# Gated layer of dilated window attention and a chunked recurrent scan

A Trainium2 kernel in Tile, and a series of changes to it. Each change is traced through the code, then its result is given.

The kernel normalises and transposes the input into `hh` and `hl`, a high and a low part, so that each product with a weight is three float32r matmuls per k, accumulated in one PSUM tile. `swa` runs twelve head-and-group units of 16 steps each, projects q, k and v, and interleaves attention stages for earlier steps between the matmul groups. `cunits` then runs the remaining projections in blocks of 512 positions, and `hook` fires queued events (attention tail, inverse, scan, final weight loads) between matmuls. Weights arrive as raw float32 tiles by SP DMA and are split by ScalarE and either VectorE or GpSimd, and the last weights reuse the space of `hh` and `hl`. Semaphores and slot waits are derived from the traced reads and writes, so a reader is ordered only behind writers that stand earlier in the code.

## The inputs

The reference program's inputs, by name, type and shape:

~~~text
x: float32 [1, 2048, 1024]
norm_w: float32 [1, 1024]
w_in: float32 [1, 1024, 9224]
conv_w: float32 [1, 4, 1, 1536]
dn_a_log: float32 [1, 4]
dn_dt_bias: float32 [1, 4]
dn_norm_w: float32 [1, 128]
q_norm_w: float32 [1, 3, 128]
k_norm_w: float32 [1, 3, 128]
w_branch_dn: float32 [1, 512, 1024]
w_branch_swa: float32 [1, 512, 1024]
w_out: float32 [1, 1024, 1024]
~~~

## The kernel

This version passes the check below. Parts that the changes do not touch are left out, as marked.

~~~python
import numpy as np
from contextlib import ExitStack
import concourse.bass as bass
from concourse import mybir
F32 = mybir.dt.float32
F32R = mybir.dt.float32r
AF = mybir.ActivationFunctionType
ALU = mybir.AluOpType
PSUM = bass.MemoryType.PSUM
P = 128
T = 2048
D = 1024
KT = D // P
NB = 4
H = 4
G = 3
EPS = 1e-6
NEG = -1e30
SCALE = P ** -0.5
RECW = 704
R_KD, R_KT, R_LO, R_AT, R_QT, R_VS = 0, 128, 256, 320, 448, 576
NIN = 9224
AB_UNIT = (0, 2)
C_DN = 0
C_DNZ = 1536
C_AB = 2048
C_SQ = 2056
C_SK = C_SQ + 1536
C_SV = C_SK + 1536
C_SZ = C_SV + 1536
C_GT = C_SZ + 512
def dr(ap, off, dims):
    return bass.AP(tensor=ap.tensor, offset=ap.offset + off, ap=[list(d) for d in dims])
class Net:
    def __init__(self, ctx, tc, ins, out):
        self.ctx, self.tc, self.nc = ctx, tc, tc.nc
        self.i, self.out = ins, out
    def scratch(self, name, shape):
        return self.tc.dram_tile(shape, F32, name=name)
    def setup(self):
        tc, nc, ctx, i = self.tc, self.nc, self.ctx, self.i
        self.cp = cp = ctx.enter_context(tc.tile_pool(name="const", bufs=1))
        hp = ctx.enter_context(tc.tile_pool(name="hp", bufs=1))
        self.rawp = ctx.enter_context(tc.tile_pool(name="rawp", bufs=3))
        self.ps = ctx.enter_context(tc.tile_pool(name="ps", bufs=2, space=PSUM))
        self.hh = hp.tile([P, NB, KT, 512], F32R, name="hh")
        self.hl = hp.tile([P, NB, KT, 512], F32R, name="hl")
        self.hhf = self.hh.bitcast(F32)
        self.ident = cp.tile([P, P], F32, name="ident")
        self.mhalf = cp.tile([P, 8], F32, name="mhalf")
        nc.vector.memset(self.mhalf, -0.5)
        self.ab = cp.tile([P, 8, 16], F32, name="ab")
# ... lines 53 to 65 left out
        self.oscr = self.scratch("oscr", [T, G, H, 130])
    def split(self, raw, h, l, eng):
        self.nc.scalar.activation(h, raw, AF.Copy)
        eng.tensor_tensor(out=l, in0=raw, in1=h.bitcast(F32), op=ALU.subtract)
    def x_setup(self, xp):
        nc = self.nc
        self.xp = xp
        self.xt, self.xn = {}, {}
        self.x_load(0)
        self.nwb = xp.tile([P, D], F32, name="nwb", bufs=1)
        nc.sync.dma_start(self.nwb, dr(self.i["norm_w"], 0, [[0, P], [1, D]]))
        nc.sync.dma_start(self.ident, self.i["ident"])
        self.x_norm(0)
    def x_load(self, t):
        self.xt[t] = self.xp.tile([P, D], F32, name="xt", bufs=2)
        self.nc.sync.dma_start(self.xt[t], dr(self.i["x"], P * t * D, [[D, P], [1, D]]))
    def x_norm(self, t):
        nc = self.nc
        xt = self.xt.pop(t)
        st = self.xp.tile([P, 2], F32, name="xst", bufs=2)
        xn = self.xn[t] = self.xp.tile([P, D], F32, name="xn", bufs=2)
        nc.scalar.activation(xn, xt, AF.Square, accum_out=st[:, 0:1])
        nc.gpsimd.tensor_scalar(out=st[:, 0:1], in0=st[:, 0:1], scalar1=1.0 / D, scalar2=EPS,
                                op0=ALU.mult, op1=ALU.add)
        nc.gpsimd.tensor_tensor(out=st[:, 1:2], in0=st[:, 0:1], in1=self.mhalf[:, 0:1], op=ALU.pow)
        nc.vector.scalar_tensor_tensor(out=xn, in0=xt, scalar=st[:, 1:2], in1=self.nwb, op0=ALU.mult, op1=ALU.mult)
    def x_trans(self, t):
        nc = self.nc
        xn = self.xn.pop(t)
        n, c = t // 4, (t % 4) * P
        for half in range(2):
            pt = self.ps.tile([P, 512], F32, name="mm", bufs=3)
# ... lines 98 to 105 left out
    def swa_setup(self, sp):
        nc, i = self.nc, self.i
        self.sp = sp
        self.mask = sp.tile([P, 384], F32, name="mask", bufs=1)
        self.kq = sp.tile([P, 2, 3, P], F32R, name="kq", bufs=1)
        nc.vector.memset(self.kq[:, :, 0:2, :].bitcast(F32), 0.0)
        self.slot = 0
        self.rope = sp.tile([P, 16, 32], F32, name="rope", bufs=1)
        self.att = []
        self.att_next = 0
    def w384(self, wp, h, g, first=False):
        nc, i = self.nc, self.i
        if h == 0:
            self.wqk = self.sp.tile([P, 2, P], F32, name="wqk", bufs=1)
            nc.sync.dma_start(self.wqk[:, 0, :], dr(i["q_norm_w"], g * P, [[0, P], [1, P]]))
            nc.sync.dma_start(self.wqk[:, 1, :], dr(i["k_norm_w"], g * P, [[0, P], [1, P]]))
        wqk = self.wqk
        wh = wp[0].tile([P, KT, wp[1]], F32R, name="wh")
        wl = wp[0].tile([P, KT, wp[1]], F32R, name="wl")
        yield wh, wl, wqk
        if (h, g) == AB_UNIT:
            raw = self.rawp.tile([P, 4, P], F32, name="raw")[:, 0, 0:KT * 8].rearrange("p (k c) -> p k c", c=8)
            nc.sync.dma_start(raw, dr(i["w_in"], C_AB, [[NIN, P], [P * NIN, KT], [1, 8]]))
            self.split(raw, wh[:, :, 384:], wl[:, :, 384:], nc.gpsimd)
        for k in (0, 4):
            for j, c in enumerate((C_SQ, C_SK, C_SV)):
                raw = self.rawp.tile([P, 4, P], F32, name="raw")
                nc.sync.dma_start(raw, dr(i["w_in"], k * P * NIN + c + g * 512 + h * P,
                                          [[NIN, P], [P * NIN, 4], [1, P]]))
                self.split(raw, wh[:, k:k + 4, j * P:(j + 1) * P], wl[:, k:k + 4, j * P:(j + 1) * P],
                           nc.gpsimd if first and not k and j != 1 else nc.vector)
                yield
    def s_proj(self, s, ks):
        nc = self.nc
        if s["pr"] is None:
            s["pr"] = self.ps.tile([P, 512], F32, name="mm", bufs=3)
        pr, (wh, wl, _), t = s["pr"], s["w"], s["t"]
        cs = slice((t % 4) * P, (t % 4) * P + P)
        w = 392 if (s["h"], s["g"]) == AB_UNIT else 384
        for k in ks:
            a, b = self.hh[:, t // 4, k, cs], self.hl[:, t // 4, k, cs]
            nc.tensor.matmul(pr[:, :w], a, wh[:, k, :w], start=(k == 0), stop=False)
            nc.tensor.matmul(pr[:, :w], a, wl[:, k, :w], start=False, stop=False)
            nc.tensor.matmul(pr[:, :w], b, wh[:, k, :w], start=False, stop=(k == KT - 1))
    def s_norm(self, s):
        nc, sp, g, t = self.nc, self.sp, s["g"], s["t"]
        pr = s["pr"]
        st = sp.tile([P, 4], F32, name="st", bufs=2)
        if g:
            rec = sp.tile([P, 3, P], F32, name="rec", bufs=2)
            qk, v = rec[:, 0:2, :], rec[:, 2, :]
        else:
            qk = s["qk"] = sp.tile([P, 2, P], F32, name="qk", bufs=3)
            v = s["v"] = sp.tile([P, P], F32, name="v", bufs=6)
# ... lines 160 to 162 left out
        if (s["h"], g) == AB_UNIT:
            nc.vector.tensor_copy(self.ab[:, :, t], pr[:, 384:392])
        nc.gpsimd.tensor_scalar(out=st[:, 0:2], in0=st[:, 0:2], scalar1=1.0 / P, scalar2=EPS,
                                op0=ALU.mult, op1=ALU.add)
        nc.gpsimd.tensor_tensor(out=st[:, 2:4], in0=st[:, 0:2], in1=self.mhalf[:, 0:2], op=ALU.pow)
        for j in range(2):
            nc.vector.scalar_tensor_tensor(out=qk[:, j, :], in0=pr[:, j * P:(j + 1) * P], scalar=st[:, 2 + j:3 + j],
                                           in1=s["w"][2][:, j, :], op0=ALU.mult, op1=ALU.mult)
        rope = self.rope[:, t, :]
        t1 = sp.tile([P, 2, 2, 16], F32, name="t1", bufs=1)
        t2 = sp.tile([P, 2, 2, 16], F32, name="t2", bufs=1)
        x = qk[:, :, 0:32].rearrange("p a (b c) -> p a b c", c=16)
        cb = rope[:, 0:16].unsqueeze(1).unsqueeze(1).to_broadcast([P, 2, 2, 16])
        sb = rope[:, 16:32].unsqueeze(1).unsqueeze(1).to_broadcast([P, 2, 2, 16])
        nc.gpsimd.tensor_tensor(out=t1, in0=x, in1=cb, op=ALU.mult)
        nc.gpsimd.tensor_tensor(out=t2, in0=x, in1=sb, op=ALU.mult)
        nc.gpsimd.tensor_tensor(out=x[:, :, 0, :], in0=t1[:, :, 0, :], in1=t2[:, :, 1, :], op=ALU.subtract)
        nc.gpsimd.tensor_tensor(out=x[:, :, 1, :], in0=t1[:, :, 1, :], in1=t2[:, :, 0, :], op=ALU.add)
        if g:
            nc.sync.dma_start(dr(self.rscr[s["h"]][g - 1], t * P * 384, [[384, P], [1, 384]]),
                              rec.rearrange("p a c -> p (a c)"))
    def a_load(self, a):
        if a["g"]:
            g, u = a["g"], a["i"]
            off, st = (512 * (u % 4) + u // 4, 4) if g == 1 else (u, 16)
            src = self.rscr[a["h"]][g - 1]
            qk = a["qk"] = self.sp.tile([P, 2, P], F32, name="qk", bufs=3)
            v = a["v"] = self.sp.tile([P, P], F32, name="v", bufs=6)
            self.nc.sync.dma_start(qk.rearrange("p a c -> p (a c)"), dr(src, off * 384, [[st * 384, P], [1, 256]]))
            self.nc.sync.dma_start(v, dr(src, off * 384 + 256, [[st * 384, P], [1, P]]))
        else:
            a["qk"], a["v"] = a["s"]["qk"], a["s"]["v"]
    def a_trans(self, a):
        nc = self.nc
        pt = self.ps.tile([P, 512], F32, name="tp", bufs=2)
# ... lines 198 to 200 left out
        if a["g"] == 2:
            a["kqT"] = self.sp.tile([P, 2, P], F32, name="kqT", bufs=1)
# ... lines 203 to 207 left out
    def a_score(self, a):
        nc, sp, slot = self.nc, self.sp, a["slot"]
        lo, hi = a["span"] = (0, 256) if a["prev"] else (slot * P, slot * P + P)
        sc = self.ps.tile([P, 512], F32, name="sc", bufs=2)
# ... lines 212 to 218 left out
        ol = a["ol"] = sp.tile([P, 130], F32, name="ol", bufs=3)
# ... lines 220 to 223 left out
        p = a["p"] = sp.tile([P, 256], F32, name="p", bufs=2)
        nc.scalar.activation(p[:, lo:hi], sc[:, 256 + lo:256 + hi], AF.Exp, bias=ol[:, 128:129], scale=SCALE,
                             accum_out=ol[:, 129:130])
    def a_ptrans(self, a):
        nc, sp, (lo, hi) = self.nc, self.sp, a["span"]
        pt = self.ps.tile([P, 512], F32, name="tp", bufs=2)
        for c in range(lo, hi, P):
            nc.tensor.transpose(pt[:, c:c + P], a["p"][:, c:c + P], self.ident)
        pT = a["pT"] = sp.tile([P, 256], F32, name="pT", bufs=2)
        nc.scalar.activation(pT[:, lo:hi], pt[:, lo:hi], AF.Copy)
    def a_pv(self, a):
        nc, g, u, slot = self.nc, a["g"], a["i"], a["slot"]
        po = self.ps.tile([P, 512], F32, name="po", bufs=1)
        if a["prev"]:
            nc.tensor.matmul(po[:, :P], a["pT"][:, P - slot * P:256 - slot * P], a["prev"]["v"], start=True, stop=False)
        nc.tensor.matmul(po[:, :P], a["pT"][:, slot * P:slot * P + P], a["v"], start=not a["prev"], stop=True)
        ol = a["ol"]
        nc.vector.tensor_copy(ol[:, :P], po[:, :P])
        row = G * H * 130
        off, st = ((128 * u, 1), (512 * (u % 4) + u // 4, 4), (u, 16))[g]
        nc.sync.dma_start(dr(self.oscr, off * row + (g * H + a["h"]) * 130, [[st * row, P], [1, 130]]), ol)
    def att_add(self, s, step):
        g, h, t = s["g"], s["h"], s["t"]
        if g == 0:
            new = [(t, t > 0, step + 2)]
        elif t < 15:
            return
        else:
            new = [(u, g == 1 and u % 4 > 0, step + 3) for u in range(16)]
        for u, has, ready in new:
            at = max(ready, self.att[-1]["at"] + 1) if self.att else ready
            self.slot = 1 - self.slot
            self.att.append(dict(g=g, h=h, i=u, s=s, at=at, slot=self.slot, prev=self.att[-1] if has else None))
    def att_slots(self, step, which):
        for a in self.att:
            d = step - a["at"]
            if "qk" not in a and (d == 0 or (d == -2 and which == 0 and a["g"])):
                self.a_load(a)
            if which == 0 and d == 2:
                self.a_ptrans(a)
            elif which == 1 and d == 1:
                self.a_score(a)
            elif which == 2 and d == 2:
                self.a_pv(a)
            elif which == 2 and d == 0:
                self.a_trans(a)
        self.att = [a for a in self.att if step - a["at"] < 4]
    def swa(self, units, wps, xctx):
        nc = self.nc
        step = self.step
        nu = len(units)
        gen = self.w384(wps[0](), *units[0], first=True)
        w = {0: next(gen)}
        for _ in range(2):
            next(gen)
        self.x_load(1)
        nc.sync.dma_start(self.rope, self.i["rope"])
        nc.sync.dma_start(self.mask, self.i["mask"])
        self.x_trans(0)
        for _ in gen:
            pass
        self.x_norm(1)
        for u in range(nu):
            gen = None
            for t in range(16):
                if u == 0 and t + 2 < 16:
                    self.x_load(t + 2)
                s = dict(h=units[u][0], g=units[u][1], t=t, pr=None, w=w[u])
                self.s_proj(s, (0, 1))
                self.att_slots(step, 0)
                self.s_proj(s, (2, 3))
                self.att_slots(step, 1)
                if u == 0 and t < 15:
                    self.x_trans(t + 1)
                    if t < 14:
                        self.x_norm(t + 2)
                    else:
                        xctx.close()
                self.s_proj(s, (4, 5))
                self.att_slots(step, 2)
                self.s_proj(s, (6, 7))
                self.s_norm(s)
                self.att_add(s, step)
                if u + 1 < nu and t >= (14 if u == 0 else 6):
                    if gen is None:
                        gen = self.w384(wps[(u + 1) % 2](), *units[u + 1])
                        w[u + 1] = next(gen)
                    for _ in range(3 if u == 0 else 1):
                        next(gen, None)
                step += 1
        self.step = step
    def att_drain(self):
        while self.att:
            self.att_slots(self.step, 0)
            self.att_slots(self.step, 1)
            self.att_slots(self.step, 2)
            self.step += 1
    def at(self, delay, fn):
        self.ev.append((self.tick + delay, len(self.ev), fn))
    def hook(self):
        self.tick += 1
        while True:
            due = sorted([e for e in self.ev if e[0] <= self.tick], key=lambda e: e[:2])
            if not due:
                return
            self.ev.remove(due[0])
            due[0][2]()
    def att_background(self):
        def go(which):
            if not self.att:
                return
            self.att_slots(self.step, which)
            if which == 2:
                self.step += 1
            self.at(1, lambda: go((which + 1) % 3))
        self.at(1, lambda: go(0))
    def w128(self, c):
        wh = self.wp.tile([P, KT, P], F32R, name="wh1", bufs=2)
        wl = self.wp.tile([P, KT, P], F32R, name="wl1", bufs=2)
        nc = self.nc
        for k in (0, 4):
            raw = self.rawp.tile([P, 4, P], F32, name="raw")
            nc.sync.dma_start(raw, dr(self.i["w_in"], k * P * NIN + c, [[NIN, P], [P * NIN, 4], [1, P]]))
            self.split(raw, wh[:, k:k + 4, :], wl[:, k:k + 4, :], nc.gpsimd)
        return wh, wl
    def cunits(self, units, pre, tail):
        nc = self.nc
        w = self.w128(units[0][0])
        for u, (c, fn) in enumerate(units):
            if u in pre:
                pre[u]()
            wh, wl = w
            for n in range(NB):
                if u + 1 == len(units) and n == 2:
                    tail()
                pr = self.ps.tile([P, 512], F32, name="mm", bufs=3)
                for k in range(KT):
                    a, b = self.hh[:, n, k, :], self.hl[:, n, k, :]
                    nc.tensor.matmul(pr, wh[:, k, :], a, start=(k == 0), stop=False)
                    nc.tensor.matmul(pr, wh[:, k, :], b, start=False, stop=False)
                    nc.tensor.matmul(pr, wl[:, k, :], a, start=False, stop=(k == KT - 1))
                    if k % 2:
                        self.hook()
                fn(n, pr)
                if n == 0 and u + 1 < len(units):
                    w = self.w128(units[u + 1][0])
    def flush(self):
        while self.ev:
            self.hook()
    def dn_setup(self, wp, sm, dp):
        nc, i = self.nc, self.i
        self.wp, self.dp = wp, dp
        self.cw = sm.tile([P, 12, 4], F32, name="cw", bufs=1)
        for j in range(4):
            nc.sync.dma_start(self.cw[:, :, j], dr(i["conv_w"], j * 1536, [[1, P], [P, 12]]))
        self.cmask = sm.tile([P, P], F32, name="cmask", bufs=1)
        nc.sync.dma_start(self.cmask, i["cmask"])
        col = lambda n: sm.tile([P, 64], F32, name=n, bufs=1)
        self.beta, self.ngc, self.nlc, self.egc, self.ek, self.eglb = (
            col(n) for n in ("beta", "ngc", "nlc", "egc", "ek", "eglb"))
        self.nbr, self.ksn, self.vss, self.cq = (col(n) for n in ("nbr", "ksn", "vss", "cq"))
    def ab_math(self):
        nc, i, dp = self.nc, self.i, self.dp
        with self.tc.tile_pool(name="abp", bufs=1) as ap:
            tt = lambda n, w=P: ap.tile([64, w], F32, name=n)
            B, A = tt("B"), tt("A")
            pt = self.ps.tile([P, 512], F32, name="tp", bufs=2)
            for j, x in enumerate((B, A)):
                nc.tensor.transpose(pt[:64, j * P:(j + 1) * P], self.ab[:, j * 4:j * 4 + 4, :].rearrange("p h t -> p (h t)"),
                                    self.ident)
# ... lines 394 to 397 left out
            V = nc.vector
# ... lines 399 to 441 left out
            pt = self.ps.tile([P, 512], F32, name="tp", bufs=2)
# ... lines 443 to 448 left out
    def conv(self, n, ct, pr, dst):
        nc, dp = self.nc, self.dp
        xr = dp.tile([P, 515], F32, name="xr", bufs=2)
# ... lines 452 to 457 left out
        acc = dp.tile([P, 512], F32, name="acc", bufs=2)
# ... lines 459 to 464 left out
        nc.vector.scalar_tensor_tensor(out=dst, in0=dst, scalar=1.0, in1=acc, op0=ALU.add, op1=ALU.mult)
    def recput(self, n, h, col, width, src, parts=P):
        self.nc.sync.dma_start(dr(self.rec, n * 4 * P * H * RECW + h * RECW + col,
                                  [[H * RECW, parts], [P * H * RECW, 4], [1, width]]), src)
    def k_block(self, h, n, pr):
        nc, dp = self.nc, self.dp
        if n == 0:
            self.kT = dp.tile([P, T], F32, name="kT", bufs=1)
            self.E = dp.tile([P, 16, P], F32, name="E", bufs=1)
# ... lines 474 to 476 left out
        gcb = dp.tile([P, 2, 4, P], F32, name="gcb", bufs=1)
# ... lines 478 to 487 left out
        ss = dp.tile([P, 12], F32, name="ss", bufs=2)
        kd = dp.tile([P, 4, P], F32, name="st4", bufs=2)
        def pe(t0):
            pt = self.ps.tile([P, 512], F32, name="tp", bufs=2)
            for t in (t0, t0 + 1):
                nc.tensor.transpose(pt[:, (t - t0) * P:(t - t0 + 1) * P], kT[:, t * P:(t + 1) * P], self.ident)
            for t in (t0, t0 + 1):
                c = h * 16 + n * 4 + t
                a = pt[:, (t - t0) * P:(t - t0 + 1) * P]
                nc.scalar.activation(kd[:, t, :], a, AF.Square, accum_out=ss[:, t:t + 1])
                nc.scalar.activation(kd[:, t, :], a, AF.Identity, scale=self.ek[:, c:c + 1])
            if t0 == 2:
                fin()
        def fin():
            cs = slice(h * 16 + n * 4, h * 16 + n * 4 + 4)
            self.recput(n, h, R_KD, P, kd)
            G = nc.gpsimd
            G.tensor_scalar(out=ss[:, 0:4], in0=ss[:, 0:4], scalar1=4 * EPS, scalar2=None, op0=ALU.add)
            G.tensor_tensor(out=ss[:, 4:8], in0=ss[:, 0:4], in1=self.mhalf[:, 0:4], op=ALU.pow)
            G.tensor_tensor(out=ss[:, 8:12], in0=ss[:, 4:8], in1=self.beta[:, cs], op=ALU.mult)
            G.tensor_scalar(out=self.vss[:, cs], in0=ss[:, 8:12], scalar1=0.5, scalar2=None, op0=ALU.mult)
            G.tensor_tensor(out=ss[:, 8:12], in0=ss[:, 8:12], in1=ss[:, 4:8], op=ALU.mult)
            G.tensor_scalar(out=self.nbr[:, cs], in0=ss[:, 8:12], scalar1=-1.0, scalar2=None, op0=ALU.mult)
            G.tensor_tensor(out=self.ksn[:, cs], in0=self.nbr[:, cs], in1=self.egc[:, cs], op=ALU.mult)
        self.at(8, lambda: pe(0))
        self.at(9, lambda: pe(2))
    def q_block(self, h, n, pr):
        nc, dp = self.nc, self.dp
        qT = dp.tile([P, 512], F32, name="qT", bufs=2)
# ... lines 517 to 519 left out
        ss = dp.tile([P, 12], F32, name="ss", bufs=2)
        sq = dp.tile([P, P], F32, name="sq", bufs=1)
        kqh = dp.tile([P, 4, 2, P], F32R, name="kqh", bufs=1)
        kql = dp.tile([P, 4, 2, P], F32R, name="kql", bufs=1)
        la = dp.tile([P, 4, 2, P], F32, name="la", bufs=1)
# ... lines 525 to 529 left out
        def pe(t0):
            pt = self.ps.tile([P, 512], F32, name="tp", bufs=2)
            pk = self.ps.tile([P, 512], F32, name="sc", bufs=2)
# ... lines 533 to 544 left out
            if t0 == 2:
# ... lines 546 to 552 left out
                G = nc.gpsimd
# ... lines 554 to 558 left out
    def v_block(self, h, n, pr):
        nc, dp = self.nc, self.dp
        vT = dp.tile([P, 512], F32, name="qT", bufs=2)
        self.conv(n, 8 + h, pr, vT)
        vs = dp.tile([P, 4, P], F32, name="st4", bufs=2)
        def pe():
            pt = self.ps.tile([P, 512], F32, name="tp", bufs=2)
            for t in range(4):
                nc.tensor.transpose(pt[:, t * P:(t + 1) * P], vT[:, t * P:(t + 1) * P], self.ident)
            for t in range(4):
                c = h * 16 + n * 4 + t
                nc.scalar.activation(vs[:, t, :], pt[:, t * P:(t + 1) * P], AF.Identity, scale=self.vss[:, c:c + 1])
            self.recput(n, h, R_VS, P, vs)
        self.at(8, pe)
    def nb_out(self):
        nc = self.nc
        pt = self.ps.tile([P, 512], F32, name="tp", bufs=2)
        nc.tensor.transpose(pt[:64, :P], self.nbr, self.ident)
        t = self.dp.tile([64, P], F32, name="nbt", bufs=1)
        nc.vector.tensor_copy(t, pt[:64, :P])
        nc.sync.dma_start(dr(self.nbscr, 0, [[P, 64], [1, P]]), t)
    def inverse(self, ip, done):
        nc = self.nc
        M = ip.tile([P, 64, 64], F32, name="M", bufs=1)
        Z = ip.tile([P, 4096], F32, name="Z", bufs=1)
        nb = ip.tile([P, 64], F32, name="nb", bufs=1)
        nc.sync.dma_start(nb, dr(self.nbscr, 0, [[64, P], [1, 64]]))
        nc.sync.dma_start(Z, dr(self.lscr, 0, [[4096, P], [1, 4096]]))
        V = nc.vector
# ... lines 588 to 607 left out
    def scan(self, qp, done):
        nc = self.nc
        S = [qp.tile([P, P], F32, name=f"S{h}", bufs=1) for h in range(H)]
        for h in range(H):
            nc.gpsimd.memset(S[h], 0.0)
        vb = [qp.tile([P, H, P], F32, name=f"vb{j}", bufs=1) for j in range(2)]
        lo = [qp.tile([64, H, 64], F32, name=f"lo{j}", bufs=1) for j in range(2)]
        for j in range(2):
            nc.gpsimd.memset(vb[j], 0.0)
        t1 = [qp.tile([64, H, 64], F32, name=f"t1{j}", bufs=1) for j in range(2)]
        rec = {}
        def load(t):
            rec[t] = r = qp.tile([P, H, RECW], F32, name="rec", bufs=2)
            src = lambda col, w: dr(self.rec, t * P * H * RECW + col, [[H * RECW, P], [RECW, H], [1, w]])
            nc.sync.dma_start(r[:, :, 0:256], src(0, 256))
            nc.sync.dma_start(r[:, :, R_AT:RECW], src(R_AT, RECW - R_AT))
            nc.sync.dma_start(lo[t % 2],
                              dr(self.rec, t * P * H * RECW + R_LO, [[H * RECW, 64], [RECW, H], [1, 64]]))
            nc.sync.dma_start(t1[t % 2], dr(self.tscr, t * 2 * 4096, [[64, 64], [32 * 4096, H], [1, 64]]))
            for s in (0, 1):
                nc.sync.dma_start(vb[t % 2][s * 64:(s + 1) * 64, :, s * 64:(s + 1) * 64],
                                  dr(self.vscr, (t * 2 + s) * 4096, [[64, 64], [32 * 4096, H], [1, 64]]))
        def prep(t, half):
# ... lines 631 to 633 left out
            if half == 0:
                pz = self.ps.tile([P, 512], F32, name="sc", bufs=2)
                for h in range(H):
                    nc.tensor.matmul(pz[64:P, h * 64:h * 64 + 64], l[0:64, h, :], t1[t % 2][:, h, :], start=True, stop=True)
                z = self.zs = qp.tile([P, H, 64], F32, name="zs", bufs=1)
# ... lines 639 to 641 left out
            else:
                pz = self.ps.tile([P, 512], F32, name="sc", bufs=2)
# ... lines 644 to 647 left out
        def stage(t, g, st, x):
# ... lines 649 to 652 left out
            if st == 0:
                p1 = self.ps.tile([P, 512], F32, name="sc", bufs=2)
                qs = x["qs"] = qp.tile([P, 256], F32, name="qs", bufs=2)
                rr = x["r"] = qp.tile([P, 256], F32, name="rr", bufs=2)
# ... lines 657 to 665 left out
            elif st == 1:
                p2 = x["p2"] = self.ps.tile([P, 512], F32, name="tp", bufs=2)
                for j, h in enumerate(hs):
                    nc.tensor.matmul(p2[:, sl(j)], vb[t % 2][:, h, :], x["r"][:, sl(j)], start=True, stop=True)
                vn = x["vn"] = qp.tile([P, 256], F32, name="vn", bufs=2)
                nc.scalar.activation(vn, p2[:, :256], AF.Copy)
            elif st == 2:
                p4 = self.ps.tile([P, 512], F32, name="po", bufs=1)
# ... lines 674 to 683 left out
                os = qp.tile([P, 256], F32, name="os", bufs=2)
                ss = qp.tile([P, 8], F32, name="oss", bufs=2)
                for j, h in enumerate(hs):
                    nc.scalar.activation(os[:, sl(j)], o[:, sl(j)], AF.Square, accum_out=ss[:, j:j + 1])
                G = nc.gpsimd
# ... lines 689 to 693 left out
                G.tensor_tensor(out=ss[:, 6:8], in0=ss[:, 4:6], in1=cqv, op=ALU.mult)
                for j, h in enumerate(hs):
                    nc.vector.tensor_scalar(out=os[:, sl(j)], in0=o[:, sl(j)], scalar1=ss[:, 6 + j:7 + j], scalar2=None,
                                            op0=ALU.mult)
                nc.sync.dma_start(dr(self.odn, t * P * 512 + g * 256, [[512, P], [1, 256]]), os)
        load(0)
        load(1)
        xs = {}
        def go(t, st):
            for g in (0, 1):
                stage(t, g, st, xs.setdefault((t, g), {}))
            if st:
                prep(t + 1, st - 1)
            if st == 2:
                rec.pop(t)
                if t + 2 < 16:
                    load(t + 2)
                t, st = t + 1, -1
            if t < 16:
                self.at(1, lambda: go(t, st + 1))
            else:
                self.at(1, done)
        self.at(26, lambda: prep(0, 0))
        self.at(28, lambda: prep(0, 1))
        self.at(29, lambda: go(0, 0))
    def z_block(self, i, n, pr):
        nc = self.nc
        t = self.gp.tile([P, 512], F32, name="gt", bufs=2)
        nc.scalar.activation(t, pr, AF.Tanh, scale=0.5)
        nc.vector.scalar_tensor_tensor(out=t, in0=t, scalar=1.0, in1=pr, op0=ALU.add, op1=ALU.mult)
        nc.sync.dma_start(dr(self.zscr, i * P * T + n * 512, [[T, P], [1, 512]]), t)
    def g_block(self, i, n, pr):
        nc = self.nc
        t = self.gp.tile([P, 512], F32, name="gt", bufs=2)
        nc.scalar.activation(t, pr, AF.Tanh, scale=0.5)
        nc.sync.dma_start(dr(self.gscr, i * P * T + n * 512, [[T, P], [1, 512]]), t)
    def fin_setup(self, fp):
        nc, i = self.nc, self.i
        self.fp = fp
        self.dnw = fp.tile([P, 1], F32, name="dnw", bufs=1)
        nc.sync.dma_start(self.dnw, dr(i["dn_norm_w"], 0, [[1, P], [1, 1]]))
        nc.vector.tensor_scalar(out=self.dnw, in0=self.dnw, scalar1=0.5, scalar2=None, op0=ALU.mult)
        half = lambda a, j: a[:, 2 * j:2 * j + 2].rearrange("p n k c -> p (n k c)").rearrange("p (k c) -> p k c", c=D)
        self.wbh, self.wbl = half(self.hh, 0), half(self.hl, 0)
        self.woh, self.wol = half(self.hh, 1), half(self.hl, 1)
    def w_fin(self, which, k0, m):
        nc, i = self.nc, self.i
        raw = self.fp.tile([P, 4, P], F32, name="raw2", bufs=3) if k0 else self.rawp.tile([P, 4, P], F32, name="raw")
        src = (i["w_branch_dn"] if k0 == 0 else i["w_branch_swa"]) if which == 0 else i["w_out"]
        off = 0 if which == 0 else k0 * P * D
        nc.sync.dma_start(raw, dr(src, off + m * P, [[D, P], [P * D, 4], [1, P]]))
        h, l = ((self.wbh, self.wbl), (self.woh, self.wol))[which]
        hv, lv = h[:, k0:k0 + 4, m * P:(m + 1) * P], l[:, k0:k0 + 4, m * P:(m + 1) * P]
        nc.scalar.activation(hv, raw, AF.Copy)
        eng = nc.gpsimd if (k0 and m % 2) else nc.vector
        eng.tensor_tensor(out=lv, in0=raw, in1=hv.bitcast(F32), op=ALU.subtract)
    def combine(self, t):
        nc, fp, V = self.nc, self.fp, self.nc.vector
        oc = fp.tile([P, G, H, 130], F32, name="oc", bufs=1)
        nc.sync.dma_start(oc.rearrange("p g h c -> p (g h c)"), dr(self.oscr, t * P * G * H * 130, [[G * H * 130, P], [1, G * H * 130]]))
        sm = fp.tile([P, 4, 12], F32, name="cs", bufs=1)
        nm, ls = oc[:, :, :, 128], oc[:, :, :, 129]
        mn, e, c, r = sm[:, 0, 0:4], sm[:, 1, :].rearrange("p (g h) -> p g h", h=H), \
            sm[:, 2, :].rearrange("p (g h) -> p g h", h=H), sm[:, 3, 0:4]
        V.tensor_reduce(out=mn.unsqueeze(2), in_=nm.rearrange("p g h -> p h g"), axis=mybir.AxisListType.X, op=ALU.min)
        V.tensor_tensor(out=e, in0=mn.unsqueeze(1).to_broadcast([P, G, H]), in1=nm, op=ALU.subtract)
        nc.scalar.activation(e, e, AF.Exp)
        V.tensor_tensor(out=c, in0=e, in1=ls, op=ALU.mult)
        V.tensor_reduce(out=r.unsqueeze(2), in_=c.rearrange("p g h -> p h g"), axis=mybir.AxisListType.X, op=ALU.add)
        V.reciprocal(r, r)
        V.tensor_tensor(out=c, in0=e, in1=r.unsqueeze(1).to_broadcast([P, G, H]), op=ALU.mult)
        o = fp.tile([P, H, P], F32, name="osw", bufs=2)
# ... lines 766 to 769 left out
        V.tensor_tensor(out=o, in0=o, in1=oc[:, 2, :, 0:P], op=ALU.add)
        return o
    def o_load(self, t, x):
        nc, fp = self.nc, self.fp
        od = fp.tile([P, H, P], F32, name="od", bufs=2)
        nc.sync.dma_start(od.rearrange("p h c -> p (h c)"), dr(self.odn, t * P * 512, [[512, P], [1, 512]]))
        x[t] = (od, self.combine(t))
    def o_prep(self, t, b, x, oh, ol):
        nc, fp = self.nc, self.fp
        z = fp.tile([P, H, P], F32, name="z", bufs=2)
        nc.sync.dma_start(z, dr(self.zscr, b * 4 * P * T + t * P, [[T, P], [P * T, 4], [1, P]]))
        pt = self.ps.tile([P, 512], F32, name="tp", bufs=2)
        for h in range(H):
            nc.tensor.transpose(pt[:, h * P:(h + 1) * P], x[t][b][:, h, :], self.ident)
        nc.vector.scalar_tensor_tensor(out=z, in0=pt.rearrange("p (h c) -> p h c", c=P),
                                       scalar=(0.5 if b else self.dnw), in1=z, op0=ALU.mult, op1=ALU.mult)
        hv, lv = oh[:, b * 4:b * 4 + 4, (t % 2) * P:(t % 2) * P + P], ol[:, b * 4:b * 4 + 4, (t % 2) * P:(t % 2) * P + P]
        nc.scalar.activation(hv, z, AF.Copy)
        nc.gpsimd.tensor_tensor(out=lv, in0=z, in1=hv.bitcast(F32), op=ALU.subtract)
    def fin_y(self, nb, m, oh, ol, mh, ml):
        nc, fp = self.nc, self.fp
        gt = fp.tile([P, 2, 256], F32, name="gt4", bufs=3)
        nc.sync.dma_start(gt, dr(self.gscr, m * P * T + nb * 256, [[T, P], [8 * P * T, 2], [1, 256]]))
        pr = self.ps.tile([P, 512], F32, name="mm", bufs=3)
        ms = slice(m * P, (m + 1) * P)
        for b in range(2):
            o = pr[:, b * 256:(b + 1) * 256]
            for k in range(b * 4, b * 4 + 4):
                nc.tensor.matmul(o, self.wbh[:, k, ms], oh[:, k, :], start=(k == b * 4), stop=False)
                nc.tensor.matmul(o, self.wbh[:, k, ms], ol[:, k, :], start=False, stop=False)
                nc.tensor.matmul(o, self.wbl[:, k, ms], oh[:, k, :], start=False, stop=(k == b * 4 + 3))
            self.hook()
        nc.vector.scalar_tensor_tensor(out=gt, in0=gt, scalar=1.0, in1=pr.rearrange("p (b c) -> p b c", c=256),
                                       op0=ALU.add, op1=ALU.mult)
        nc.gpsimd.tensor_tensor(out=gt[:, 0, :], in0=gt[:, 0, :], in1=gt[:, 1, :], op=ALU.add)
        nc.scalar.activation(mh[:, m, :], gt[:, 0, :], AF.Copy)
        nc.gpsimd.tensor_tensor(out=ml[:, m, :], in0=gt[:, 0, :], in1=mh[:, m, :].bitcast(F32), op=ALU.subtract)
    def fin_out(self, t, half, mh, ml):
        nc, lp = self.nc, self.lp
        xt = lp.tile([P, 512], F32, name="xo", bufs=2)
        nc.sync.dma_start(xt, dr(self.i["x"], t * P * D + half * 512, [[D, P], [1, 512]]))
        pr = self.ps.tile([P, 512], F32, name="mm", bufs=3)
        cs, hs = slice((t % 2) * P, (t % 2) * P + P), slice(half * 512, half * 512 + 512)
        for k in range(KT):
            nc.tensor.matmul(pr, mh[:, k, cs], self.woh[:, k, hs], start=(k == 0), stop=False)
            nc.tensor.matmul(pr, mh[:, k, cs], self.wol[:, k, hs], start=False, stop=False)
            nc.tensor.matmul(pr, ml[:, k, cs], self.woh[:, k, hs], start=False, stop=(k == KT - 1))
            if k % 2:
                self.hook()
        ot = lp.tile([P, 512], F32, name="ot", bufs=2)
        nc.vector.scalar_tensor_tensor(out=ot, in0=pr, scalar=0.5, in1=xt, op0=ALU.mult, op1=ALU.add)
        nc.sync.dma_start(dr(self.out, t * P * D + half * 512, [[D, P], [1, 512]]), ot)
    def o_start(self, nb, x, d=0):
        oh = self.fp.tile([P, KT, 256], F32R, name="oh", bufs=1)
        ol = self.fp.tile([P, KT, 256], F32R, name="ol2", bufs=1)
        for j, (t, b) in enumerate(((2 * nb, 0), (2 * nb, 1), (2 * nb + 1, 0), (2 * nb + 1, 1))):
            self.at(d + 2 * j, lambda t=t, b=b: self.o_prep(t, b, x, oh, ol))
        if d == 0:
            self.hook()
        return oh, ol
    def run(self):
        from functools import partial
        tc = self.tc
        tile_ = dict(reuse_waits="tile")
        pool = lambda st, name, side="left": st.enter_context(tc.tile_pool(name=name, bufs=1, side=side, **tile_))
        self.setup()
        sws, wst, xst, late = ExitStack(), ExitStack(), ExitStack(), ExitStack()
        sp = pool(sws, "sp", "right")
        wpa = pool(wst, "wpa")
        self.x_setup(pool(xst, "xp"))
        self.swa_setup(sp)
        wpb = []
        def get_b():
            if not wpb:
                wpb.append(pool(wst, "wpb"))
            return wpb[0]
        self.swa([(h, g) for g in range(G) for h in range(H)], [lambda: (wpa, 392), lambda: (get_b(), 384)], xst)
        wst.close()
        cst, smst, dst, ist, qst, fst = (ExitStack() for _ in range(6))
        sm = pool(cst, "sm")
        wp = pool(cst, "w1")
        self.gp = pool(cst, "gp")
        self.dn_setup(wp, sm, self.gp)
        self.att_background()
        self.at(2, self.ab_math)
        xo = {}
        def open_dn():
            while self.att:
                self.hook()
            sws.close()
            self.dp = pool(dst, "dp", "right")
        def start_inverse():
            self.nb_out()
            dst.close()
            self.inverse(pool(ist, "ip", "right"), start_scan)
        def start_scan():
            ist.close()
            self.scan(pool(qst, "qp", "right"), start_fin)
        def start_fin():
            qst.close()
            self.fin_setup(pool(fst, "fp", "right"))
            self.o_load(0, xo)
            self.at(8, lambda: self.o_load(1, xo))
            self.at(12, lambda: xo.update(o0=self.o_start(0, xo)))
        pieces = [(0, k0, m) for m in range(8) for k0 in (0, 4)] + [(1, k0, m) for m in range(8) for k0 in (0, 4)]
        pieces.reverse()
        def take(n):
            for _ in range(n):
                if pieces:
                    self.w_fin(*pieces.pop())
        def tail():
            for j in range(8):
                self.at(j + 1, lambda: take(2))
        zu = [(C_DNZ + j * P, partial(self.z_block, j)) for j in range(4)]
        zu += [(C_SZ + j * P, partial(self.z_block, 4 + j)) for j in range(4)]
        gu = [(C_GT + j * P, partial(self.g_block, j)) for j in range(16)]
        du = []
        for h in range(H):
            for j, f in ((1, self.k_block), (0, self.q_block), (2, self.v_block)):
                du.append((C_DN + j * 512 + h * P, partial(f, h)))
        first, rest = zu[:3], zu[3:] + gu
        self.cunits(first + du + rest, {3: open_dn, 15: lambda: self.at(9, start_inverse)}, tail)
        self.flush()
        cst.close()
# ... lines 894 to 896 left out
        for nb in range(nbk):
            mh = self.lp.tile([P, KT, 256], F32R, name="mh", bufs=1)
            ml = self.lp.tile([P, KT, 256], F32R, name="ml", bufs=1)
            if nb + 1 < nbk:
                d = 0 if nb else 8
                self.at(4 + d, lambda: self.o_load(2 * nb + 2, xo))
                self.at(10 + d, lambda: self.o_load(2 * nb + 3, xo))
            for m in range(8):
                self.fin_y(nb, m, oh, ol, mh, ml)
                take((3, 3, 3, 3, 2, 2, 0, 0)[m])
            if nb + 1 < nbk:
                oh, ol = self.o_start(nb + 1, xo, 0 if nb else 6)
            for t in (2 * nb, 2 * nb + 1):
                for half in range(2):
                    take(8)
                    self.fin_out(t, half, mh, ml)
            self.flush()
        fst.close()
def consts():
    ident = np.eye(P, dtype=np.float32)
    o = np.arange(P)
    cur = np.where(o[None, :] <= o[:, None], 0.0, NEG)
    mask = np.concatenate([cur, np.where(o[None, :] >= o[:, None], 0.0, NEG), cur], axis=1).astype(np.float32)
    inv = np.float32(500000.0) ** (-np.arange(0, 32, 2, dtype=np.float32) / np.float32(32))
    pos = np.arange(T, dtype=np.float32).reshape(16, P).T
    ang = (pos[:, :, None] * inv.astype(np.float32)).astype(np.float64)
    c, s = np.cos(ang), np.sin(ang)
    rope = np.concatenate([c, s], axis=2).astype(np.float32)
    cmask = np.where(o[None, :] >= o[:, None], 0.0, NEG).astype(np.float32)
    return {"cmask": cmask, "ident": ident, "mask": mask, "rope": rope}
_INS = ["x", "norm_w", "w_in", "conv_w", "dn_a_log", "dn_dt_bias", "dn_norm_w", "q_norm_w", "k_norm_w",
        "w_branch_dn", "w_branch_swa", "w_out"]
def kernel(**inputs):
    import concourse.bacc as bacc
    import concourse.tile as tile
    from concourse.bass_utils import run_bass_kernel_spmd
    nc = bacc.Bacc("TRN2", target_bir_lowering=False, num_devices=1)
    data = {name: np.ascontiguousarray(inputs[name]) for name in _INS}
    data.update(consts())
    arrays, ins = {}, {}
    for name, a in data.items():
        arrays[f"in_{name}_dram"] = a
        ins[name] = nc.dram_tensor(f"in_{name}_dram", a.shape, mybir.dt.from_np(a.dtype), kind="ExternalInput").ap()
    out = nc.dram_tensor("out_0_dram", (1, T, D), F32, kind="ExternalOutput").ap()
# ... lines 941 to 946 left out
~~~

## The check

Each version is built for the chip and then run in the instruction-level simulator with its race detector on. The run must end, and the outputs must be finite and agree with the reference within bounds. A version can fail by a data race (a PSUM bank conflict among them), a semaphore race, a deadlock, NaN or inf, wrong values, a read of memory that it has not written, or a refusal by the build. The simulator fills memory that was never written with NaN and refuses most reads of bytes that still belong to an earlier tile. Tile gives a tile its slot at its first write; tiles of one tag take their slots in the order in which the code first writes them, while other ready work may be reordered; a deadlock over slots is found when the kernel is built.

## Change 1, to the kernel above

~~~diff
--- before.py
+++ after.py
@@ -127,14 +127,22 @@
             raw = self.rawp.tile([P, 4, P], F32, name="raw")[:, 0, 0:KT * 8].rearrange("p (k c) -> p k c", c=8)
             nc.sync.dma_start(raw, dr(i["w_in"], C_AB, [[NIN, P], [P * NIN, KT], [1, 8]]))
             self.split(raw, wh[:, :, 384:], wl[:, :, 384:], nc.gpsimd)
-        for k in (0, 4):
-            for j, c in enumerate((C_SQ, C_SK, C_SV)):
-                raw = self.rawp.tile([P, 4, P], F32, name="raw")
-                nc.sync.dma_start(raw, dr(i["w_in"], k * P * NIN + c + g * 512 + h * P,
-                                          [[NIN, P], [P * NIN, 4], [1, P]]))
-                self.split(raw, wh[:, k:k + 4, j * P:(j + 1) * P], wl[:, k:k + 4, j * P:(j + 1) * P],
-                           nc.gpsimd if first and not k and j != 1 else nc.vector)
-                yield
+        parts = [(k, j) for k in (0, 4) for j in range(3)]
+        raws = []
+        def load():
+            k, j = parts[len(raws)]
+            raw = self.rawp.tile([P, 4, P], F32, name="raw")
+            nc.sync.dma_start(raw, dr(i["w_in"], k * P * NIN + (C_SQ, C_SK, C_SV)[j] + g * 512 + h * P,
+                                      [[NIN, P], [P * NIN, 4], [1, P]]))
+            raws.append(raw)
+        load()
+        yield
+        for n, (k, j) in enumerate(parts):
+            if n + 1 < len(parts):
+                load()
+            self.split(raws[n], wh[:, k:k + 4, j * P:(j + 1) * P], wl[:, k:k + 4, j * P:(j + 1) * P],
+                       nc.gpsimd if first and not k and j != 1 else nc.vector)
+            yield
     def s_proj(self, s, ks):
         nc = self.nc
         if s["pr"] is None:
@@ -274,7 +282,7 @@
         nu = len(units)
         gen = self.w384(wps[0](), *units[0], first=True)
         w = {0: next(gen)}
-        for _ in range(2):
+        for _ in range(3):
             next(gen)
         self.x_load(1)
         nc.sync.dma_start(self.rope, self.i["rope"])
@@ -308,7 +316,7 @@
                     if gen is None:
                         gen = self.w384(wps[(u + 1) % 2](), *units[u + 1])
                         w[u + 1] = next(gen)
-                    for _ in range(3 if u == 0 else 1):
+                    for _ in range(4 if u == 0 else 1):
                         next(gen, None)
                 step += 1
         self.step = step
@@ -337,18 +345,22 @@
                 self.step += 1
             self.at(1, lambda: go((which + 1) % 3))
         self.at(1, lambda: go(0))
-    def w128(self, c):
+    def w128(self, c, ahead=True):
         wh = self.wp.tile([P, KT, P], F32R, name="wh1", bufs=2)
         wl = self.wp.tile([P, KT, P], F32R, name="wl1", bufs=2)
         nc = self.nc
-        for k in (0, 4):
+        for j, k in enumerate((0, 4)):
             raw = self.rawp.tile([P, 4, P], F32, name="raw")
             nc.sync.dma_start(raw, dr(self.i["w_in"], k * P * NIN + c, [[NIN, P], [P * NIN, 4], [1, P]]))
-            self.split(raw, wh[:, k:k + 4, :], wl[:, k:k + 4, :], nc.gpsimd)
+            part = lambda k=k, raw=raw: self.split(raw, wh[:, k:k + 4, :], wl[:, k:k + 4, :], nc.gpsimd)
+            if ahead:
+                self.at(4 * j + 4, part)
+            else:
+                part()
         return wh, wl
     def cunits(self, units, pre, tail):
         nc = self.nc
-        w = self.w128(units[0][0])
+        w = self.w128(units[0][0], ahead=False)
         for u, (c, fn) in enumerate(units):
             if u in pre:
                 pre[u]()
@@ -742,6 +754,9 @@
         src = (i["w_branch_dn"] if k0 == 0 else i["w_branch_swa"]) if which == 0 else i["w_out"]
         off = 0 if which == 0 else k0 * P * D
         nc.sync.dma_start(raw, dr(src, off + m * P, [[D, P], [P * D, 4], [1, P]]))
+        return which, k0, m, raw
+    def w_split(self, which, k0, m, raw):
+        nc = self.nc
         h, l = ((self.wbh, self.wbl), (self.woh, self.wol))[which]
         hv, lv = h[:, k0:k0 + 4, m * P:(m + 1) * P], l[:, k0:k0 + 4, m * P:(m + 1) * P]
         nc.scalar.activation(hv, raw, AF.Copy)
@@ -843,7 +858,9 @@
             if not wpb:
                 wpb.append(pool(wst, "wpb"))
             return wpb[0]
-        self.swa([(h, g) for g in range(G) for h in range(H)], [lambda: (wpa, 392), lambda: (get_b(), 384)], xst)
+        E = mybir.EngineType
+        with tc.manual_schedule(engines={E.PE, E.Activation, E.DVE, E.Pool, E.SP}):
+            self.swa([(h, g) for g in range(G) for h in range(H)], [lambda: (wpa, 392), lambda: (get_b(), 384)], xst)
         wst.close()
         cst, smst, dst, ist, qst, fst = (ExitStack() for _ in range(6))
         sm = pool(cst, "sm")
@@ -873,13 +890,18 @@
             self.at(12, lambda: xo.update(o0=self.o_start(0, xo)))
         pieces = [(0, k0, m) for m in range(8) for k0 in (0, 4)] + [(1, k0, m) for m in range(8) for k0 in (0, 4)]
         pieces.reverse()
-        def take(n):
+        ahead = []
+        def take(n, keep=3):
             for _ in range(n):
                 if pieces:
-                    self.w_fin(*pieces.pop())
+                    ahead.append(self.w_fin(*pieces.pop()))
+                    if len(ahead) > keep:
+                        self.w_split(*ahead.pop(0))
+            while ahead and (not pieces or keep == 0):
+                self.w_split(*ahead.pop(0))
         def tail():
             for j in range(8):
-                self.at(j + 1, lambda: take(2))
+                self.at(j + 1, lambda j=j: take(2, 3 if j < 7 else 0))
         zu = [(C_DNZ + j * P, partial(self.z_block, j)) for j in range(4)]
         zu += [(C_SZ + j * P, partial(self.z_block, 4 + j)) for j in range(4)]
         gu = [(C_GT + j * P, partial(self.g_block, j)) for j in range(16)]
~~~

The change issues raw weight loads ahead of their splits in `w384`, `w128` and `take`, and runs `swa` under `manual_schedule` with PE, Activation, DVE, Pool and SP in code order. Two things are to be checked: whether the single-buffered `wqk` reload can wait for its slot in SP's order without holding back work that frees it, and whether `take`'s outstanding loads fit the `raw` and `raw2` slots.

`wqk` has `bufs=1`. The unit with h = 0 and g = 1 is unit 4, and its `w384` first runs in unit 3 at t = 6, so both `wqk` loads enter SP's order there. The old tile is still read as `s["w"][2]` by `s_norm` of unit 3 up to t = 15. Behind the reload in SP's order stands the raw load of part 0. At t = 7 `self.split` has ScalarE copy that raw tile, and the subtraction on `nc.vector` reads the copy. VectorE keeps code order, so `s_norm` at t = 8 to 15 stands behind that subtraction.

The circle closes over one slot: the reload waits for `s_norm` at t = 15, that for the subtraction, that for the copy, that for the raw load, and that for the reload.

In `take`, k0 alternates 0 and 4 and at most four loads await a split, so two use `raw` and two `raw2`, each with three slots. That place fits, but the build cannot get past the `wqk` reload.

Verdict: it deadlocks.

Result: the version deadlocked.

~~~text
DeadlockException: Deadlock detected!
Tile wqk_4066 (needed by I-4067, InstDMACopy from kernel.py::120) is waiting for a slot of tag 'wqk' (without tag= or offset=, a tile's tag is its name) of pool 'sp' (bufs=1); all of that tag's slots are held by wqk_119.
If the tiles on a line above must be live at the same time, raise bufs= for their tag or give some of them another tag.
  line 963, in kernel: with tile.TileContext(nc) as tc:
~~~

## Change 2, to the kernel above

~~~diff
--- before.py
+++ after.py
@@ -127,14 +127,22 @@
             raw = self.rawp.tile([P, 4, P], F32, name="raw")[:, 0, 0:KT * 8].rearrange("p (k c) -> p k c", c=8)
             nc.sync.dma_start(raw, dr(i["w_in"], C_AB, [[NIN, P], [P * NIN, KT], [1, 8]]))
             self.split(raw, wh[:, :, 384:], wl[:, :, 384:], nc.gpsimd)
-        for k in (0, 4):
-            for j, c in enumerate((C_SQ, C_SK, C_SV)):
-                raw = self.rawp.tile([P, 4, P], F32, name="raw")
-                nc.sync.dma_start(raw, dr(i["w_in"], k * P * NIN + c + g * 512 + h * P,
-                                          [[NIN, P], [P * NIN, 4], [1, P]]))
-                self.split(raw, wh[:, k:k + 4, j * P:(j + 1) * P], wl[:, k:k + 4, j * P:(j + 1) * P],
-                           nc.gpsimd if first and not k and j != 1 else nc.vector)
-                yield
+        parts = [(k, j) for k in (0, 4) for j in range(3)]
+        raws = []
+        def load():
+            k, j = parts[len(raws)]
+            raw = self.rawp.tile([P, 4, P], F32, name="raw")
+            nc.sync.dma_start(raw, dr(i["w_in"], k * P * NIN + (C_SQ, C_SK, C_SV)[j] + g * 512 + h * P,
+                                      [[NIN, P], [P * NIN, 4], [1, P]]))
+            raws.append(raw)
+        load()
+        yield
+        for n, (k, j) in enumerate(parts):
+            if n + 1 < len(parts):
+                load()
+            self.split(raws[n], wh[:, k:k + 4, j * P:(j + 1) * P], wl[:, k:k + 4, j * P:(j + 1) * P],
+                       nc.gpsimd if first and not k and j != 1 else nc.vector)
+            yield
     def s_proj(self, s, ks):
         nc = self.nc
         if s["pr"] is None:
@@ -274,7 +282,7 @@
         nu = len(units)
         gen = self.w384(wps[0](), *units[0], first=True)
         w = {0: next(gen)}
-        for _ in range(2):
+        for _ in range(3):
             next(gen)
         self.x_load(1)
         nc.sync.dma_start(self.rope, self.i["rope"])
@@ -308,7 +316,7 @@
                     if gen is None:
                         gen = self.w384(wps[(u + 1) % 2](), *units[u + 1])
                         w[u + 1] = next(gen)
-                    for _ in range(3 if u == 0 else 1):
+                    for _ in range(4 if u == 0 else 1):
                         next(gen, None)
                 step += 1
         self.step = step
@@ -337,14 +345,18 @@
                 self.step += 1
             self.at(1, lambda: go((which + 1) % 3))
         self.at(1, lambda: go(0))
-    def w128(self, c):
+    def w128(self, c, ahead=True):
         wh = self.wp.tile([P, KT, P], F32R, name="wh1", bufs=2)
         wl = self.wp.tile([P, KT, P], F32R, name="wl1", bufs=2)
         nc = self.nc
-        for k in (0, 4):
+        for j, k in enumerate((0, 4)):
             raw = self.rawp.tile([P, 4, P], F32, name="raw")
             nc.sync.dma_start(raw, dr(self.i["w_in"], k * P * NIN + c, [[NIN, P], [P * NIN, 4], [1, P]]))
-            self.split(raw, wh[:, k:k + 4, :], wl[:, k:k + 4, :], nc.gpsimd)
+            part = lambda k=k, raw=raw: self.split(raw, wh[:, k:k + 4, :], wl[:, k:k + 4, :], nc.gpsimd)
+            if ahead:
+                self.at(4 * j + 4, part)
+            else:
+                part()
         return wh, wl
     def cunits(self, units, pre, tail):
         nc = self.nc
@@ -742,6 +754,9 @@
         src = (i["w_branch_dn"] if k0 == 0 else i["w_branch_swa"]) if which == 0 else i["w_out"]
         off = 0 if which == 0 else k0 * P * D
         nc.sync.dma_start(raw, dr(src, off + m * P, [[D, P], [P * D, 4], [1, P]]))
+        return which, k0, m, raw
+    def w_split(self, which, k0, m, raw):
+        nc = self.nc
         h, l = ((self.wbh, self.wbl), (self.woh, self.wol))[which]
         hv, lv = h[:, k0:k0 + 4, m * P:(m + 1) * P], l[:, k0:k0 + 4, m * P:(m + 1) * P]
         nc.scalar.activation(hv, raw, AF.Copy)
@@ -843,7 +858,9 @@
             if not wpb:
                 wpb.append(pool(wst, "wpb"))
             return wpb[0]
-        self.swa([(h, g) for g in range(G) for h in range(H)], [lambda: (wpa, 392), lambda: (get_b(), 384)], xst)
+        E = mybir.EngineType
+        with tc.manual_schedule(engines={E.PE, E.Activation, E.DVE, E.Pool}):
+            self.swa([(h, g) for g in range(G) for h in range(H)], [lambda: (wpa, 392), lambda: (get_b(), 384)], xst)
         wst.close()
         cst, smst, dst, ist, qst, fst = (ExitStack() for _ in range(6))
         sm = pool(cst, "sm")
@@ -873,13 +890,18 @@
             self.at(12, lambda: xo.update(o0=self.o_start(0, xo)))
         pieces = [(0, k0, m) for m in range(8) for k0 in (0, 4)] + [(1, k0, m) for m in range(8) for k0 in (0, 4)]
         pieces.reverse()
-        def take(n):
+        ahead = []
+        def take(n, keep=3):
             for _ in range(n):
                 if pieces:
-                    self.w_fin(*pieces.pop())
+                    ahead.append(self.w_fin(*pieces.pop()))
+                    if len(ahead) > keep:
+                        self.w_split(*ahead.pop(0))
+            while ahead and (not pieces or keep == 0):
+                self.w_split(*ahead.pop(0))
         def tail():
             for j in range(8):
-                self.at(j + 1, lambda: take(2))
+                self.at(j + 1, lambda j=j: take(2, 3 if j < 7 else 0))
         zu = [(C_DNZ + j * P, partial(self.z_block, j)) for j in range(4)]
         zu += [(C_SZ + j * P, partial(self.z_block, 4 + j)) for j in range(4)]
         gu = [(C_GT + j * P, partial(self.g_block, j)) for j in range(16)]
~~~

The change issues raw weight loads ahead of their splits, defers all of `w128`'s splits to hook events, and fixes the order of the four compute engines in `swa`. Two things are to be checked: whether the `wqk` reload can take its one slot while the four engines keep code order, and whether each `wh1` and `wl1` half is written before the matmuls of `cunits` that read it.

The set given to `manual_schedule` holds PE, Activation, DVE and Pool, and only SP DMAs write `wqk`. The reload for unit 4 is traced in unit 3 at t = 6, and the last reader of the old tile is `s_norm` of unit 3 at t = 15. Raw loads and `ol` stores may pass the waiting reload, so VectorE reaches that reader, the slot frees, and `s_norm` of unit 4 reads the new tile. This place holds.

`w = self.w128(units[0][0])` takes `ahead=True`, so both splits become events with delays 4 and 8. `hook` runs after k = 1, 3, 5 and 7, so the first split is traced after k = 7 of n = 0 and the second after n = 1. All 24 matmuls of n = 0 read `wh1` or `wl1` before any instruction writes them, beginning with `wh[:, k, :]` at k = 0.

No writer stands earlier, so nothing orders that read. Pool `w1` opens after `wst.close()`, and the bytes read are still those of an earlier weight tile. A chip would multiply by them too.

Verdict: it reads memory that it has not written, or goes out of bounds.

Result: the version read memory that it had not written, or went out of bounds.

~~~text
RuntimeError: Attempt to read data for sbuf tensor wh1_13088 (id: 1795) accessed memory that's potentially conflicting with
  - wh_10342 (line 123, 
~~~

## Change 3, to the kernel above

~~~diff
--- before.py
+++ after.py
@@ -127,14 +127,22 @@
             raw = self.rawp.tile([P, 4, P], F32, name="raw")[:, 0, 0:KT * 8].rearrange("p (k c) -> p k c", c=8)
             nc.sync.dma_start(raw, dr(i["w_in"], C_AB, [[NIN, P], [P * NIN, KT], [1, 8]]))
             self.split(raw, wh[:, :, 384:], wl[:, :, 384:], nc.gpsimd)
-        for k in (0, 4):
-            for j, c in enumerate((C_SQ, C_SK, C_SV)):
-                raw = self.rawp.tile([P, 4, P], F32, name="raw")
-                nc.sync.dma_start(raw, dr(i["w_in"], k * P * NIN + c + g * 512 + h * P,
-                                          [[NIN, P], [P * NIN, 4], [1, P]]))
-                self.split(raw, wh[:, k:k + 4, j * P:(j + 1) * P], wl[:, k:k + 4, j * P:(j + 1) * P],
-                           nc.gpsimd if first and not k and j != 1 else nc.vector)
-                yield
+        parts = [(k, j) for k in (0, 4) for j in range(3)]
+        raws = []
+        def load():
+            k, j = parts[len(raws)]
+            raw = self.rawp.tile([P, 4, P], F32, name="raw")
+            nc.sync.dma_start(raw, dr(i["w_in"], k * P * NIN + (C_SQ, C_SK, C_SV)[j] + g * 512 + h * P,
+                                      [[NIN, P], [P * NIN, 4], [1, P]]))
+            raws.append(raw)
+        load()
+        yield
+        for n, (k, j) in enumerate(parts):
+            if n + 1 < len(parts):
+                load()
+            self.split(raws[n], wh[:, k:k + 4, j * P:(j + 1) * P], wl[:, k:k + 4, j * P:(j + 1) * P],
+                       nc.gpsimd if first and not k and j != 1 else nc.vector)
+            yield
     def s_proj(self, s, ks):
         nc = self.nc
         if s["pr"] is None:
@@ -274,7 +282,7 @@
         nu = len(units)
         gen = self.w384(wps[0](), *units[0], first=True)
         w = {0: next(gen)}
-        for _ in range(2):
+        for _ in range(3):
             next(gen)
         self.x_load(1)
         nc.sync.dma_start(self.rope, self.i["rope"])
@@ -308,7 +316,7 @@
                     if gen is None:
                         gen = self.w384(wps[(u + 1) % 2](), *units[u + 1])
                         w[u + 1] = next(gen)
-                    for _ in range(3 if u == 0 else 1):
+                    for _ in range(4 if u == 0 else 1):
                         next(gen, None)
                 step += 1
         self.step = step
@@ -337,18 +345,22 @@
                 self.step += 1
             self.at(1, lambda: go((which + 1) % 3))
         self.at(1, lambda: go(0))
-    def w128(self, c):
+    def w128(self, c, ahead=True):
         wh = self.wp.tile([P, KT, P], F32R, name="wh1", bufs=2)
         wl = self.wp.tile([P, KT, P], F32R, name="wl1", bufs=2)
         nc = self.nc
-        for k in (0, 4):
+        for j, k in enumerate((0, 4)):
             raw = self.rawp.tile([P, 4, P], F32, name="raw")
             nc.sync.dma_start(raw, dr(self.i["w_in"], k * P * NIN + c, [[NIN, P], [P * NIN, 4], [1, P]]))
-            self.split(raw, wh[:, k:k + 4, :], wl[:, k:k + 4, :], nc.gpsimd)
+            part = lambda k=k, raw=raw: self.split(raw, wh[:, k:k + 4, :], wl[:, k:k + 4, :], nc.gpsimd)
+            if ahead:
+                self.at(4 * j + 4, part)
+            else:
+                part()
         return wh, wl
     def cunits(self, units, pre, tail):
         nc = self.nc
-        w = self.w128(units[0][0])
+        w = self.w128(units[0][0], ahead=False)
         for u, (c, fn) in enumerate(units):
             if u in pre:
                 pre[u]()
@@ -742,6 +754,9 @@
         src = (i["w_branch_dn"] if k0 == 0 else i["w_branch_swa"]) if which == 0 else i["w_out"]
         off = 0 if which == 0 else k0 * P * D
         nc.sync.dma_start(raw, dr(src, off + m * P, [[D, P], [P * D, 4], [1, P]]))
+        return which, k0, m, raw
+    def w_split(self, which, k0, m, raw):
+        nc = self.nc
         h, l = ((self.wbh, self.wbl), (self.woh, self.wol))[which]
         hv, lv = h[:, k0:k0 + 4, m * P:(m + 1) * P], l[:, k0:k0 + 4, m * P:(m + 1) * P]
         nc.scalar.activation(hv, raw, AF.Copy)
@@ -843,7 +858,9 @@
             if not wpb:
                 wpb.append(pool(wst, "wpb"))
             return wpb[0]
-        self.swa([(h, g) for g in range(G) for h in range(H)], [lambda: (wpa, 392), lambda: (get_b(), 384)], xst)
+        E = mybir.EngineType
+        with tc.manual_schedule(engines={E.PE, E.Activation, E.DVE, E.Pool}):
+            self.swa([(h, g) for g in range(G) for h in range(H)], [lambda: (wpa, 392), lambda: (get_b(), 384)], xst)
         wst.close()
         cst, smst, dst, ist, qst, fst = (ExitStack() for _ in range(6))
         sm = pool(cst, "sm")
@@ -873,13 +890,18 @@
             self.at(12, lambda: xo.update(o0=self.o_start(0, xo)))
         pieces = [(0, k0, m) for m in range(8) for k0 in (0, 4)] + [(1, k0, m) for m in range(8) for k0 in (0, 4)]
         pieces.reverse()
-        def take(n):
+        ahead = []
+        def take(n, keep=3):
             for _ in range(n):
                 if pieces:
-                    self.w_fin(*pieces.pop())
+                    ahead.append(self.w_fin(*pieces.pop()))
+                    if len(ahead) > keep:
+                        self.w_split(*ahead.pop(0))
+            while ahead and (not pieces or keep == 0):
+                self.w_split(*ahead.pop(0))
         def tail():
             for j in range(8):
-                self.at(j + 1, lambda: take(2))
+                self.at(j + 1, lambda j=j: take(2, 3 if j < 7 else 0))
         zu = [(C_DNZ + j * P, partial(self.z_block, j)) for j in range(4)]
         zu += [(C_SZ + j * P, partial(self.z_block, 4 + j)) for j in range(4)]
         gu = [(C_GT + j * P, partial(self.g_block, j)) for j in range(16)]
~~~

The change issues raw weight loads ahead of their splits in `w384`, `w128` and `take`, and keeps PE, Activation, DVE and Pool in code order within `swa`. Two things are to be checked: whether `take`'s loads awaiting `w_split` fit the three slots each of `raw` and `raw2`, and whether `w128`'s deferred splits come before the next unit's matmuls on `wh1` and `wl1`.

`pieces` alternates k0 = 0, loaded into `raw`, and k0 = 4, loaded into `raw2`. `take` appends a load and splits the oldest once `len(ahead) > keep`, so at most four loads await a split, two per tag against three slots. `tail` takes 2 in each of 8 events, and the eighth has `keep` 0, so all 16 pieces of `wbh` and `wbl` are split before `fin_y`. In the first block the calls take 3, 3, 3, 3, 2 and 2, which empties `pieces`; `not pieces` drains the rest before `fin_out`.

The first `w128` call has `ahead=False` and splits inline before any matmul of `cunits`. A later call follows the four hooks of n = 0; its delays 4 and 8 land after k = 7 of n = 1 and of n = 2 at the latest. The next unit's matmuls come after n = 3, so both halves are written first. Its two raw tiles fit three slots.

In `swa`, SP is outside the ordered set, so raw loads may pass a `wqk` reload that waits for `s_norm`. After its first yield the next unit's `w384` generator needs seven resumptions, and it gets eight in unit 0 and ten in each later unit, so every part is split.

Verdict: it passes the check.

Result: the version passed the check.
